# Turning the delta-rule outputs through vector-engine block transposes and a DRAM round trip instead of tensor-engine transposes, with the scheduling guards around that step removed

A Trainium2 kernel in Tile, reviewed for correctness before it was run.

## The reference

~~~python
import jax, jax.numpy as jnp
from jax import lax
import numpy as np
D_MODEL = 2048
BATCH = 1
SEQ = 256
DEPTH = 1
GDN_HEADS = 8
GDN_HEAD_DIM = 128
GDN_WIDTH = GDN_HEADS * GDN_HEAD_DIM
CONV_WIDTH = 4
GDN_CHUNK = 64
MOBA_HEADS = 8
MOBA_HEAD_DIM = 128
MOBA_WIDTH = MOBA_HEADS * MOBA_HEAD_DIM
MOBA_BLOCK = 256
MOBA_TOPK = 3
MOBA_QCHUNK = 128
NORM_EPS = 1e-6
NEG_INF = -1e30
SPLITS = (3 * GDN_WIDTH, GDN_WIDTH, GDN_HEADS, GDN_HEADS, 3 * MOBA_WIDTH, MOBA_WIDTH, D_MODEL, D_MODEL)
IN_WIDTH = 3 * GDN_WIDTH + GDN_WIDTH + 2 * GDN_HEADS + 3 * MOBA_WIDTH + MOBA_WIDTH + 2 * D_MODEL
kernel_name = "hybrid_gdn_moba_gated_merge"
def rms_norm(x, w):
    xf = x.astype(jnp.float32)
    y = xf * lax.rsqrt(jnp.mean(xf * xf, axis=-1, keepdims=True) + NORM_EPS)
    return (y * w.astype(jnp.float32)).astype(x.dtype)
def l2_normalize(x):
    return x * lax.rsqrt(jnp.sum(x * x, axis=-1, keepdims=True) + NORM_EPS)
def causal_depthwise_conv(x, w):
    K = w.shape[0]
    S = x.shape[1]
    xp = jnp.pad(x, ((0, 0), (K - 1, 0), (0, 0)))
    out = w[0] * xp[:, 0:S]
    for j in range(1, K):
        out = out + w[j] * xp[:, j:j + S]
    return out
def gated_delta_rule(q, k, v, beta, g):
    B, H, S, dk = q.shape
    dv = v.shape[-1]
    C = GDN_CHUNK
    N = S // C
    q = q * (dk ** -0.5)
    q = q.reshape(B, H, N, C, dk)
    k = k.reshape(B, H, N, C, dk)
    v = v.reshape(B, H, N, C, dv)
    beta = beta.reshape(B, H, N, C)
    g = jnp.cumsum(g.reshape(B, H, N, C), axis=-1)
    kb = k * beta[..., None]
    vb = v * beta[..., None]
    incl = jnp.tril(jnp.ones((C, C), dtype=bool))
    strict = jnp.tril(jnp.ones((C, C), dtype=bool), -1)
    decay = jnp.exp(jnp.where(incl, g[..., :, None] - g[..., None, :], NEG_INF))
    L = jnp.where(strict, jnp.einsum('bhnid,bhnjd->bhnij', kb, k) * decay, 0.0)
    eye = jnp.eye(C, dtype=jnp.float32)
    T = lax.linalg.triangular_solve(L + eye, jnp.broadcast_to(eye, L.shape), left_side=True, lower=True)
    u = jnp.einsum('bhnij,bhnje->bhnie', T, vb)
    w = jnp.einsum('bhnij,bhnjd->bhnid', T, kb * jnp.exp(g)[..., None])
    intra = jnp.where(incl, jnp.einsum('bhnid,bhnjd->bhnij', q, k) * decay, 0.0)
    qg = q * jnp.exp(g)[..., None]
    kdec = k * jnp.exp(g[..., -1:] - g)[..., None]
    g_last = jnp.exp(g[..., -1])
    xs = (jnp.moveaxis(qg, 2, 0), jnp.moveaxis(kdec, 2, 0), jnp.moveaxis(u, 2, 0),
          jnp.moveaxis(w, 2, 0), jnp.moveaxis(intra, 2, 0), jnp.moveaxis(g_last, 2, 0))
    def step(state, inp):
        qg_i, kd_i, u_i, w_i, a_i, gl_i = inp
        v_new = u_i - jnp.einsum('bhcd,bhde->bhce', w_i, state)
        o = jnp.einsum('bhcd,bhde->bhce', qg_i, state) + jnp.einsum('bhij,bhje->bhie', a_i, v_new)
        state = state * gl_i[..., None, None] + jnp.einsum('bhcd,bhce->bhde', kd_i, v_new)
        return state, o
    state0 = jnp.zeros((B, H, dk, dv), jnp.float32)
    _, o = lax.scan(step, state0, xs)
    return jnp.moveaxis(o, 0, 2).reshape(B, H, S, dv)
def moba_attention(q, k, v):
    B, S, H, d = q.shape
    NB = -(-S // MOBA_BLOCK)
    S_pad = NB * MOBA_BLOCK
    QC = MOBA_QCHUNK
    NQ = S // QC
    k_sel = min(MOBA_TOPK, NB)
    pad = ((0, 0), (0, S_pad - S), (0, 0), (0, 0))
    kp = jnp.pad(k, pad).reshape(B, NB, MOBA_BLOCK, H, d).transpose(0, 3, 1, 2, 4)
    vp = jnp.pad(v, pad).reshape(B, NB, MOBA_BLOCK, H, d).transpose(0, 3, 1, 2, 4)
    kmean = jnp.mean(kp.astype(jnp.float32), axis=3)
    qh = q.transpose(0, 2, 1, 3)
    gate = jnp.einsum('bhsd,bhnd->bhsn', qh.astype(jnp.float32), kmean)
    q_blk = jnp.arange(S) // MOBA_BLOCK
    fully_past = jnp.arange(NB)[None, :] < q_blk[:, None]
    gate = jnp.where(fully_past, gate, NEG_INF)
    _, idx = lax.top_k(gate, k_sel)
    q_steps = qh.reshape(B, H, NQ, QC, d).transpose(0, 2, 1, 3, 4).reshape(B * NQ, H, QC, d)
    idx_steps = idx.reshape(B, H, NQ, QC, k_sel).transpose(0, 2, 1, 3, 4).reshape(B * NQ, H, QC, k_sel)
    b_ids = jnp.repeat(jnp.arange(B, dtype=jnp.int32), NQ)
    c_ids = jnp.tile(jnp.arange(NQ, dtype=jnp.int32), B)
    scale = MOBA_HEAD_DIM ** -0.5
    hh = jnp.arange(H)[:, None, None]
    def step(args):
        qc, ic, b, c = args
        kb = kp[b]
        vb = vp[b]
        kg = kb[hh, ic]
        vg = vb[hh, ic]
        own = (c * QC) // MOBA_BLOCK
        ko = lax.dynamic_index_in_dim(kb, own, axis=1, keepdims=False)
        vo = lax.dynamic_index_in_dim(vb, own, axis=1, keepdims=False)
        s_past = jnp.einsum('hqd,hqjpd->hqjp', qc, kg, preferred_element_type=jnp.float32)
        s_past = s_past.reshape(H, QC, k_sel * MOBA_BLOCK)
        s_own = jnp.einsum('hqd,hpd->hqp', qc, ko, preferred_element_type=jnp.float32)
        t_abs = c * QC + jnp.arange(QC)
        slot_ok = jnp.arange(k_sel)[None, :] < (t_abs // MOBA_BLOCK)[:, None]
        slot_ok = jnp.broadcast_to(slot_ok[:, :, None], (QC, k_sel, MOBA_BLOCK)).reshape(QC, k_sel * MOBA_BLOCK)
        own_ok = (own * MOBA_BLOCK + jnp.arange(MOBA_BLOCK))[None, :] <= t_abs[:, None]
        mask = jnp.concatenate([slot_ok, own_ok], axis=-1)[None]
        s = jnp.concatenate([s_past, s_own], axis=-1) * scale
        p = jax.nn.softmax(jnp.where(mask, s, NEG_INF), axis=-1).astype(vg.dtype)
        p_past = p[..., :k_sel * MOBA_BLOCK].reshape(H, QC, k_sel, MOBA_BLOCK)
        p_own = p[..., k_sel * MOBA_BLOCK:]
        return (jnp.einsum('hqjp,hqjpd->hqd', p_past, vg)
                + jnp.einsum('hqp,hpd->hqd', p_own, vo))
    o = lax.map(step, (q_steps, idx_steps, b_ids, c_ids))
    return o.reshape(B, NQ, H, QC, d).transpose(0, 1, 3, 2, 4).reshape(B, S, H * d)
def hybrid_mixer(h, w_in, conv_w, a_log, dt_bias, gdn_norm_w, w_branch_a, w_branch_b, w_out):
    B, S, _ = h.shape
    proj = h @ w_in
    offsets = []
    acc = 0
    for n in SPLITS[:-1]:
        acc += n
        offsets.append(acc)
    gdn_qkv, gdn_z, gdn_b, gdn_a, moba_qkv, moba_z, gate_a, gate_b = jnp.split(proj, offsets, axis=-1)
    qkv = jax.nn.silu(causal_depthwise_conv(gdn_qkv, conv_w)).astype(jnp.float32)
    qa, ka, va = jnp.split(qkv, 3, axis=-1)
    to_heads = lambda t: t.reshape(B, S, GDN_HEADS, GDN_HEAD_DIM).transpose(0, 2, 1, 3)
    qa, ka, va = l2_normalize(to_heads(qa)), l2_normalize(to_heads(ka)), to_heads(va)
    beta = jax.nn.sigmoid(gdn_b.astype(jnp.float32)).transpose(0, 2, 1)
    g = (-jnp.exp(a_log.astype(jnp.float32))
         * jax.nn.softplus(gdn_a.astype(jnp.float32) + dt_bias.astype(jnp.float32))).transpose(0, 2, 1)
    oa = gated_delta_rule(qa, ka, va, beta, g).transpose(0, 2, 1, 3)
    oa = oa * lax.rsqrt(jnp.mean(oa * oa, axis=-1, keepdims=True) + NORM_EPS)
    za = gdn_z.astype(jnp.float32).reshape(B, S, GDN_HEADS, GDN_HEAD_DIM)
    oa = (oa * gdn_norm_w.astype(jnp.float32) * jax.nn.silu(za)).reshape(B, S, GDN_WIDTH).astype(h.dtype)
    u_a = oa @ w_branch_a
    qb, kb, vb = jnp.split(moba_qkv, 3, axis=-1)
    to_mh = lambda t: t.reshape(B, S, MOBA_HEADS, MOBA_HEAD_DIM)
    ob = moba_attention(to_mh(qb), to_mh(kb), to_mh(vb)).astype(h.dtype)
    ob = ob * jax.nn.silu(moba_z)
    u_b = ob @ w_branch_b
    merged = jax.nn.sigmoid(gate_a) * u_a + jax.nn.sigmoid(gate_b) * u_b
    return merged @ w_out
def setup_inputs(seed: int = 0) -> dict:
    key = jax.random.key(seed)
    ks = jax.random.split(key, 12)
    f32 = jnp.float32
    x = jax.random.normal(ks[0], (BATCH, SEQ, D_MODEL), f32)
    pre_norm_w = 1.0 + 0.05 * jax.random.normal(ks[1], (DEPTH, D_MODEL), f32)
    w_in = jax.random.normal(ks[2], (DEPTH, D_MODEL, IN_WIDTH), f32) * (D_MODEL ** -0.5)
    conv_w = jax.random.normal(ks[3], (DEPTH, CONV_WIDTH, 3 * GDN_WIDTH), f32) * (CONV_WIDTH ** -0.5)
    a_log = jnp.log(jax.random.uniform(ks[4], (DEPTH, GDN_HEADS), f32, minval=1.0, maxval=16.0))
    dt = jnp.exp(jax.random.uniform(ks[5], (DEPTH, GDN_HEADS), f32, minval=np.log(1e-3), maxval=np.log(1e-1)))
    dt_bias = dt + jnp.log(-jnp.expm1(-dt))
    gdn_norm_w = 1.0 + 0.05 * jax.random.normal(ks[6], (DEPTH, GDN_HEAD_DIM), f32)
    w_branch_a = jax.random.normal(ks[7], (DEPTH, GDN_WIDTH, D_MODEL), f32) * (GDN_WIDTH ** -0.5)
    w_branch_b = jax.random.normal(ks[8], (DEPTH, MOBA_WIDTH, D_MODEL), f32) * (MOBA_WIDTH ** -0.5)
    w_out = jax.random.normal(ks[9], (DEPTH, D_MODEL, D_MODEL), f32) * (D_MODEL ** -0.5)
    post_norm_w = 1.0 + 0.05 * jax.random.normal(ks[10], (DEPTH, D_MODEL), f32)
    return {"x": x, "pre_norm_w": pre_norm_w, "w_in": w_in, "conv_w": conv_w, "a_log": a_log,
            "dt_bias": dt_bias, "gdn_norm_w": gdn_norm_w, "w_branch_a": w_branch_a,
            "w_branch_b": w_branch_b, "w_out": w_out, "post_norm_w": post_norm_w}
def reference(x, pre_norm_w, w_in, conv_w, a_log, dt_bias, gdn_norm_w, w_branch_a, w_branch_b, w_out, post_norm_w):
    for l in range(DEPTH):
        h = rms_norm(x, pre_norm_w[l])
        y = hybrid_mixer(h, w_in[l], conv_w[l], a_log[l], dt_bias[l], gdn_norm_w[l],
                         w_branch_a[l], w_branch_b[l], w_out[l])
        x = x + rms_norm(y, post_norm_w[l])
    return x
_drawn_inputs = setup_inputs
def setup_inputs(seed=0):
    import zlib
    import numpy as np
    out = dict(_drawn_inputs(seed))
    spreads = {}
    factors = {}
    for name, (base, spread) in spreads.items():
        noise = np.random.default_rng([zlib.crc32(name.encode()), seed]).standard_normal(out[name].shape)
        drawn = base * np.exp(spread * noise) if base else spread * noise
        out[name] = __import__('jax').numpy.asarray(drawn.astype(out[name].dtype))
    for name, factor in factors.items():
        out[name] = (out[name] * factor).astype(out[name].dtype)
    return out
~~~

## The kernel before

This version passed the check below.

Parts that the change does not touch are left out, as marked.

~~~python
from contextlib import ExitStack
import concourse.bass as bass
import concourse.tile as tile
from concourse import mybir
from concourse.masks import make_identity
from concourse._compat import with_exitstack
F32 = mybir.dt.float32
F32R = mybir.dt.float32r
BF16 = mybir.dt.bfloat16
AF = mybir.ActivationFunctionType
ALU = mybir.AluOpType
AX = mybir.AxisListType
P = 128
EPS = 1e-6
NEG = -1e30
WARM = 2
WARM2 = 1
STATS = 1, 2, 4, 5
PG_WAIT = 3.5
PGT_WAIT = 1
D_WAIT = 6.5
SC_WAIT = 4
T_WAIT = (5, 4, 4, 4)
M_WAIT = 2
W_WAIT = 5
L_WAIT = 6
LC_WAIT = 5.5
INV = (0.56, 2)
SLOW = 8
V_WAIT1 = 3
V_WAIT2 = 6
SV_WAIT = 1
OS_WAIT = 3
A_WAIT1 = 1.5
A_WAIT2 = 1.5
A_WAIT3 = 5
A_WAIT4 = 1
G_WAIT = (4, 5)
ORDER = (
    "q0 mv0 zg0 q1 kq2 kq3 zg1 v0 v1 v2 ga0 zm0 zm1 mv1 v3 mk0 mk1 mk2 mk3 ga1 ga2 ua0 ua1"
).split()
class Halves:
    def __init__(self, *halves):
        self.halves = halves
    def __getitem__(self, i):
        p, k, *rest = i
        n = self.halves[0].shape[1]
        first = k.start if isinstance(k, slice) else k
        o = first // n * n
        k = slice(k.start - o, k.stop - o) if isinstance(k, slice) else k - o
        return self.halves[first // n][(p, k, *rest)]
class Queue:
# ... lines 53 to 57 left out
    def tick(self):
        self.wait -= 0.5
        while self.items and self.wait <= 1e-6:
            try:
                self.wait += next(self.items[0])
            except StopIteration:
                self.items.pop(0)
        if not self.items:
            self.wait = 0.0
    def drain(self):
        while self.items:
            self.tick()
@with_exitstack
# ... lines 71 to 85 left out
):
    nc = tc.nc
    B, S, D = x.shape
    NT = S // P
    KT = D // P
    H = a_log.shape[1]
    HD = gdn_norm_w.shape[1]
    GW = H * HD
    NTAP = conv_w.shape[1]
# ... lines 95 to 101 left out
    CQ, CK, CV, CZ = 0, GW, 2 * GW, 3 * GW
    CMQ = 4 * GW + 2 * H
    CMK, CMV, CMZ = CMQ + GW, CMQ + 2 * GW, CMQ + 3 * GW
    CGA = CMQ + 4 * GW
    CGB = CGA + D
    cst = ctx.enter_context(tc.tile_pool(name="cst", bufs=1))
    big = ctx.enter_context(tc.tile_pool(name="big", bufs=1))
    wraw = ctx.enter_context(tc.tile_pool(name="wraw", bufs=3))
    wspl = ctx.enter_context(tc.tile_pool(name="wspl", bufs=3))
    wk = ctx.enter_context(tc.tile_pool(name="wk", bufs=2))
    dram = ctx.enter_context(tc.tile_pool(name="dram", bufs=1, space=bass.MemoryType.DRAM))
    early = ExitStack()
    wf = early.enter_context(tc.tile_pool(name="wf", bufs=8))
    acc = ctx.enter_context(tc.tile_pool(name="acc", bufs=4, space=bass.MemoryType.PSUM))
    aux = ctx.enter_context(tc.tile_pool(name="aux", bufs=4, space=bass.MemoryType.PSUM))
    def acc_tile(name):
        return acc.tile([P, 512], F32, tag="acc", name=name)
    def aux_tile(name):
        return aux.tile([P, 512], F32, tag="aux", name=name)
    gq, vq, mq = Queue(), Queue(), Queue()
    aq, bq = Queue(), Queue()
    after = [0]
    extra = []
    held = []
    def tick():
        after[0] -= 0.5
        for q in (gq, vq, mq, *(() if held else (aq, bq)), *extra):
            q.tick()
    pin = tc.keep_in_program_order
    def mm(*args, **kwargs):
        return pin(nc.tensor.matmul(*args, **kwargs))
    def tr(*args):
        return pin(nc.tensor.transpose(*args))
    NCV = 3 * GW // P
    nba = 2 * H
    ZG = (0, 348, 696, GW + nba)
    ZW, ZBA = ZG[3] - ZG[2], GW - ZG[2]
    nrow = cst.tile([KT, P], F32, name="nrow")
    rawk = [big.tile([P, KT // 2, 512], F32, tag=f"g{i}", name=f"rawf_k{i}") for i in range(2)]
    ones = cst.tile([P, P], F32, name="ones")
    nc.vector.memset(ones, 1.0)
    warm = aux_tile("warm")
    for i in range(WARM):
        mm(warm[:, :P], ones, ones, start=True, stop=True)
    pfirst = [acc_tile(f"a_k0_{m}") for m in range(4)]
    zeros = rawk[1][:, KT // 2 - 1]
    nc.vector.memset(zeros, 0.0)
    mm(pfirst[0], ones, zeros, start=True, stop=False)
    nc.scalar.dma_start(rawk[0][:, 0, :P], w_in[:P, CK : CK + P])
    nc.scalar.dma_start(nrow, pre_norm_w.rearrange("o (k p) -> (o k) p", p=P))
    prow = big.tile([P, P], F32, tag="ga", name="prow")
    xall = big.tile([P, NT, D], F32, tag="u1", name="x")
    xs = [xall[:, t, :] for t in range(NT)]
    for c in range(KT // 2):
        for t in range(NT):
            cs = slice(c * 256, (c + 1) * 256)
            nc.sync.dma_start(xs[t][:, cs], xf[t * P : (t + 1) * P, cs])
        for k in range(2 * c, 2 * c + 2):
            c0 = 0 if k else P
            nc.sync.dma_start(rawk[k // 8][:, k % 8, c0:], w_in[k * P : (k + 1) * P, CK + c0 : CK + 512])
    ident = cst.tile([P, P], F32, name="ident")
    make_identity(nc, ident)
    rstd = cst.tile([P, NT], F32, name="rstd")
    epst = cst.tile([P, 1], F32, name="epst")
    nc.vector.memset(epst, EPS)
    pin(nc.scalar.copy(rstd, epst.to_broadcast([P, NT])))
    nc.vector.memset(prow, 0.0)
    nc.sync.dma_start(prow[0 : NTAP * NCV, :], conv_w.rearrange("o t (m p) -> (o t m) p", p=P))
    nc.sync.dma_start(prow[NTAP * NCV : NTAP * NCV + 1, :], gdn_norm_w)
    adrow = cst.tile([1, nba], F32, name="adrow")
    nc.sync.dma_start(adrow[:, :H], a_log)
    nc.sync.dma_start(adrow[:, H:], dt_bias)
    mask_t = cst.tile([P, P], F32, name="mask_t")
# ... lines 175 to 178 left out
    tri_u = cst.tile([P, P], F32, name="tri_u")
# ... lines 180 to 183 left out
    mask_m = cst.tile([P, 2 * P], F32, name="mask_m")
# ... lines 185 to 194 left out
    xps = [cst.tile([P, NTAP - 1 + S], F32, name=f"xp_{i}") for i in range(3)]
# ... lines 196 to 199 left out
    def split(raw, shape, name):
        splits[0] += 1
        pool = fourth[0] if fourth and splits[0] % 4 == 0 else wspl
        hi = pool.tile(shape, F32R, tag="hi", name=f"hi_{name}")
        lo = pool.tile(shape, F32R, tag="lo", name=f"lo_{name}")
        nc.scalar.copy(hi, raw)
        nc.vector.tensor_tensor(lo, raw, hi.bitcast(F32), op=ALU.subtract)
        return hi, lo
    ncol = cst.tile([P, KT], F32, name="ncol")
    hT = Halves(*(big.tile([P, KT // 2, 2 * S], F32R, tag=f"hT{i}", name=f"hT_{i}") for i in range(2)))
    ssx = cst.tile([P, NT, 4], F32, name="ssx")
    def turn(c):
        pts = [aux_tile(f"hTp_{c}_{i}") for i in range(1 if c else 2)]
        pts = [pts[0][:, :S], pts[-1][:, S:]]
        for k in range(2):
            for t in range(NT):
                f = (2 * c + k) * P
                tr(pts[k][:, t * P : (t + 1) * P], xs[t][:, f : f + P], ident)
        return pts
    def turned(c, pt):
        hi = wspl.tile([P, 2, 512], F32R, tag="hi", name=f"hi_k0_{c}")
        lo = wspl.tile([P, 2, 512], F32R, tag="lo", name=f"lo_k0_{c}")
        for i in range(2):
            k = 2 * c + i
            pr, raw = pt[i], rawk[k // 8][:, k % 8]
            begin = 0 if k else P
            if k == 0:
                pin(nc.scalar.copy(hi[:, i, :P], raw[:, :P]))
                pin(nc.vector.tensor_tensor(lo[:, i, :P], raw[:, :P], hi[:, i, :P].bitcast(F32), op=ALU.subtract))
            pin(nc.scalar.activation(hT[:, k, :S], pr, AF.Copy, scale=ncol[:, k : k + 1]))
            pin(nc.scalar.copy(hi[:, i, begin:], raw[:, begin:]))
            pin(
                nc.vector.scalar_tensor_tensor(
                    hT[:, k, S:], pr, ncol[:, k : k + 1], hT[:, k, :S].bitcast(F32), op0=ALU.mult, op1=ALU.subtract
                )
            )
            pin(
                nc.vector.tensor_tensor(
                    lo[:, i, begin:], raw[:, begin:], hi[:, i, begin:].bitcast(F32), op=ALU.subtract
                )
            )
            parts.append((hi[:, i], lo[:, i]))
    def stats(c):
        cs = slice(c * 512, (c + 1) * 512)
        for t in range(NT):
            j0 = wk.tile([P, 512], BF16, tag="jy", name=f"jx_{c}_{t}")
            if t == 0:
                pin(nc.scalar.activation(j0, xs[t][:, cs], AF.Square, accum_out=ssx[:, t, c : c + 1]))
            else:
                pin(
                    nc.vector.scalar_tensor_tensor(
# ... lines 251 to 253 left out
    nrstd = cst.tile([P, NT], F32, name="nrstd")
    qscale = cst.tile([P, NT], F32, name="qscale")
    dgs = [wf.tile([P, P], F32, tag="f256", name=f"dg_{t}") for t in range(NT)]
    def root():
        pin(nc.scalar.activation(rstd, rstd, AF.Sqrt, bias=epst, scale=1.0 / D))
    def factors():
        pin(nc.vector.reciprocal(rstd, rstd))
        pin(nc.vector.tensor_scalar_mul(nrstd, rstd, -1.0))
        pin(nc.vector.tensor_scalar_mul(qscale, rstd, float(HD) ** -0.5))
        for t in range(NT):
            pin(nc.vector.tensor_scalar_mul(dgs[t], ident, rstd[:, t : t + 1]))
    parts = []
    def first_products(k, part):
        for m in range(4):
            ms, pt = slice(m * P, (m + 1) * P), pfirst[m]
            if (k, m) == (0, 0):
                if part == 0:
# ... lines 271 to 274 left out
            elif part == 0:
                mm(pt, parts[k][0][:, ms], hT[:, k, :], start=(k == 0), stop=False)
            else:
                mm(pt[:, :S], parts[k][1][:, ms], hT[:, k, :S], start=False, stop=(k == KT - 1))
    pnc = aux_tile("pnc")
    tr(pnc[:, :KT], nrow, ident[:KT, :KT])
    pin(nc.vector.tensor_copy(ncol, pnc[:, :KT]))
    pt = turn(0)
    for i in range(WARM2):
        mm(warm[:, :P], ones, ones, start=True, stop=True)
    turned(0, pt)
    for c in range(KT // 2):
        for i, part in ((0, 0), (0, 1), (1, 0), (1, 1)):
            if (i, part) == ((1, 0), (0, 1), (0, 0), (0, 1))[min(c, 3)] and 2 * c + 2 < KT:
                if c < 3 or c % 2:
                    pts = [turn(c + 1 + j) for j in range(1 if c < 3 else 2)]
                if c == STATS[-1] + 1:
                    factors()
# ... lines 293 to 300 left out
    rrow = cst.tile([P, S], F32, name="rrow")
# ... lines 302 to 305 left out
    pcol = cst.tile([P, P], F32, name="pcol")
# ... lines 307 to 310 left out
    nad = cst.tile([P, nba], F32, name="nad")
    nc.vector.tensor_copy(nad, pcp[:, P : P + nba])
    na, dtb = nad[:, :H], nad[:, H:]
    def proj_t(col, name):
        pts = [acc_tile(f"a_{name}_{m}") for m in range(2)]
        for kb in range(2):
            raw = wraw.tile([P, 8, 256], F32, tag="raw", name=f"raw_{name}_{kb}")
# ... lines 318 to 333 left out
    def proj_n(w, col, stat, nk, name, width=512, bank=acc_tile):
        pts = [bank(f"a_{name}_{t}")[:, :width] for t in range(NT)]
        for kb in range(nk // 4):
            raw = wraw.tile([P, 4, width], F32, tag="raw", name=f"raw_{name}_{kb}")
# ... lines 338 to 350 left out
    beta = cst.tile([P, NT, H], F32, name="beta")
    gcol = cst.tile([P, NT, H], F32, name="gcol")
    gx = cst.tile([P, H], F32, name="gx")
    dec = big.tile([P, H, 3 * P], F32, tag="u1", name="dec")
# ... lines 355 to 357 left out
    def decays():
        pbt = [pt[:, ZBA:ZW] for pt in pzg]
        zz = cst.tile([P, NT, H], F32, name="zz")
        sp = cst.tile([P, NT, H], F32, name="sp")
# ... lines 362 to 391 left out
        grs = cst.tile([nba, P], F32, name="grs")
        nc.vector.tensor_copy(grs, pgt[0:nba, :P])
        g_d = dram.tile([nba, P], F32, name="g_d")
        nc.gpsimd.dma_start(g_d, grs)
        grow = big.tile([P, NT, H, P], F32, tag="z0", name="grow")
# ... lines 397 to 421 left out
        one = wk.tile([P, 2], F32, tag="mx", name="one")
        pin(nc.vector.memset(one, 1.0))
        identity.append(big.tile([P, 16, 64], F32, tag="tv", name="tv"))
# ... lines 425 to 440 left out
    def halves(pt, name):
        y = wf.tile([P, S], F32, tag="f256", name=f"y_{name}")
# ... lines 443 to 458 left out
    HG = H // 2
    gsl, gvt = [], []
    for g in range(2):
        gt = big.tile([P, HG * 6 * P + NT * HG * P], F32, tag=f"g{g}", name=f"gdn_{g}")
# ... lines 463 to 468 left out
    nrm = cst.tile([P, 2, NT, H], F32, name="nrm")
    ssk, ssq = nrm[:, 0], nrm[:, 1]
    cj = cst.tile([P, NT, H], F32, name="cj")
    sk = cst.tile([P, NT, H], F32, name="sk")
    ssoo = cst.tile([P, NT, H], F32, name="ssoo")
    fo = cst.tile([P, NT, H], F32, name="fo")
    l_d = dram.tile([4, H, 64, 64], F32, name="l_d")
    t_d = dram.tile([4, H, 64, 64], F32, name="t_d")
    sc_left = [H]
    def score_pair(h, kT, qT):
        kqs = []
        for m in range(2):
            kq = big.tile([P, 2, 2 * S], F32R, tag=("tt", "tw")[m], name=f"kq_{h + m}")
# ... lines 482 to 491 left out
        for m in range(2):
            for t in range(NT):
                i = 2 * m + t
                jq = wk.tile([P, P], BF16, tag="jq", name=f"jq_{h + m}_{t}")
# ... lines 496 to 506 left out
    def scores(h, kq):
# ... lines 508 to 513 left out
        jk = wk.tile([P, P], BF16, tag="jk", name=f"jk_{h}")
# ... lines 515 to 551 left out
    def zm_tile():
        assert not decaying
        return big.tile([P, H // 2, NT, 2 * P], F32, tag="z0", name="zm")
    z_tiles = {
        "zg": lazily(lambda: big.tile([P, NT, GW], F32, tag="z2", name="zg")),
# ... lines 557 to 590 left out
    def inverse():
        lc = big.tile([P, 64, 64], F32, tag="u1", name="lc")
        (tv,) = identity
        tw = big.tile([P, 16, 64], F32, tag="tw", name="tw")
        rows = [slice(16 * r, 16 * r + 16) for r in range(4)]
        yield 0.5
        for js in rows:
            nc.gpsimd.dma_start(lc[0:32, js], l_d.rearrange("b h j i -> (b h) j i")[:, js])
        def copy(r, g):
            pin(nc.scalar.copy(lc[32 * g : 32 * g + 32, rows[r]], lc[0:32, rows[r]]))
        yield LC_WAIT
# ... lines 602 to 625 left out
        for t, tag in enumerate(("tt", "tw")):
            tl = big.tile([P, H, P], F32, tag=tag, name=f"inv_{t}")
# ... lines 628 to 634 left out
        tmp = big.tile([P, NT, H, 64], F32, tag="tv", name="tmp")
        def blocks(name):
            pts = [aux_tile(f"{name}_{t}") for t in range(NT)]
            return [pt.rearrange("p (h c) -> p h c", h=H) for pt in pts]
# ... lines 639 to 656 left out
    def moved(blocks, back, name, writer=nc.gpsimd):
        n = blocks.shape[1] // 4
        d = dram.tile([4, P, n], F32, name=f"{name}_d")
        pin(writer.dma_start(d.rearrange("i (r j) x -> (i r) (j x)", j=4), blocks))
        pin(nc.gpsimd.dma_start(back.rearrange("p (i x) -> p i x", i=4), d.rearrange("i k x -> k i x")))
    def v_tok(h, vTs):
        yield V_WAIT1
        tl = big.tile([P, 2, 4 * P], F32, tag="tt", name=f"vx_{h}")
# ... lines 665 to 691 left out
    ga_ = big.tile([P, D // 512, NT, 512], F32, tag="ga", name="ga")
# ... lines 693 to 695 left out
    def free_tile(shape, dtype, tag, name):
        gq.drain()
        return big.tile(shape, dtype, tag=tag, name=name)
# ... lines 699 to 750 left out
    def load(w, h, c, name):
        raw = wraw.tile([P, 4, 512], F32, tag="raw", name=f"raw_{name}{c}_{h}")
        nc.sync.dma_start(raw, w[h * 512 : (h + 1) * 512, c * 512 : (c + 1) * 512].rearrange("(k p) c -> p k c", p=P))
        return raw
    def seven(quarter, s_, tq, w, c, banks, name, fill=lambda i: None, done=lambda b: None):
# ... lines 756 to 759 left out
        while not (formed and s_):
            for q in (dq, sq, iq, wq, mq):
                q.tick()
        product([s_[0]], tq[0], [c12], [True], f"{name}p5")
        nc.scalar.copy(c11, c21)
        product([s_[1]], tq[1], [c21], [False], f"{name}p6")
        dq.add(steps(lambda: nc.scalar.copy(s5, c12), lambda: nc.vector.tensor_tensor(c12, s5, c21, op=ALU.subtract)))
        nc.gpsimd.dma_start(tq[1], block(w, c, 1, 0), accum_op=ALU.add)
        fill(1)
        dq.drain()
        product([quarter(0, 1)], load(w, 1, c, name), [c11], [False], f"{name}p2")
        product([s_[2]], tq[2], [c21], [False], f"{name}p7")
        dq.add(steps(lambda: nc.vector.tensor_tensor(c22, s5, c21, op=ALU.subtract), lambda: done(c11)))
        fill(2)
        product([s_[3]], load(w, 1, c + 1, name), [c12], [False], f"{name}p3")
        dq.drain()
        dq.add(steps(lambda: done(c12), lambda: done(c22)))
# ... lines 777 to 779 left out
    dq = Queue()
    extra.append(dq)
    def steps(*fs):
        for f in fs:
# ... lines 784 to 788 left out
    def branch_pair(i):
        c = 2 * i
        while not oas:
            sq.tick()
            gq.tick()
        if i:
            bq.drain()
        if not fourth:
            aq.drain()
            early.close()
            fourth.append(ctx.enter_context(tc.tile_pool(name="wx", bufs=1)))
# ... lines 800 to 805 left out
        def beside(j):
            if j == 3:
                if i == 0:
                    z = [z_tile(k, "ua2") for k in range(3)]
                    prepare(z, wa, 2, (0, 1, 2))
                else:
                    gb23 = gb_tile()[:, 2:4].rearrange("p c t n -> p (c t) n")
                    prepare((gb23, z_tile(0, "ub"), z_tile(2, "ub")), wb, 0, (0, 2, 1))
# ... lines 814 to 817 left out
    def gate_beside(n, g, col):
        quarter = quarters(hT)
        pts = [aux_tile(f"a_{n}{g}_{t}") for t in range(NT)]
        def gate(h):
            raw = load(w_in[:, col : col + D], h, g, n)
            product([quarter(0, h), quarter(1, h)], raw, pts, [h == 0] * 2, f"{n}{g}_{h}")
            if h == 3:
                for t in range(NT):
                    nc.scalar.activation(gate_place(n, g, t), pts[t], AF.Sigmoid, scale=rstd[:, t : t + 1])
        return gate
    def z_tile(i, name):
        return big.tile([P, 4, 512], F32, tag=f"z{i}", name=f"tq_{name}_{i}")
    iq = Queue()
    extra.append(iq)
    ob_sums = []
    def sum_tiles(name):
        tls = [big.tile([P, 2, 4, P], F32R, tag=tg, name=f"{name}_{tg}") for tg in ("tt", "tw", "tv")]
        last = [wk.tile([P, 4, P], F32R, tag="s", name=f"{name}4_{p}") for p in ("hi", "lo")]
        return [tl[:, 0] for tl in tls] + last[:1], [tl[:, 1] for tl in tls] + last[1:]
    def input_sums():
        hi, lo = sum_tiles("obs")
        l = big.tile([P, 4, 4, P], F32, tag="z1", name="obs_f")
        l = [l[:, i] for i in range(4)]
# ... lines 841 to 844 left out
        def less(o, a, b):
            nc.vector.tensor_tensor(l[o], l[a], l[b], op=ALU.subtract)
        def part(i):
            nc.scalar.copy(hi[i], l[i])
            nc.vector.tensor_tensor(lo[i], l[i], hi[i].bitcast(F32), op=ALU.subtract)
        yield 2
        whole(2, 1, 0)
# ... lines 852 to 867 left out
        part(3)
        ob_sums.extend(zip(hi, lo))
    def solve():
        oT = big.tile([P, H, 2 * S], F32R, tag="u1", name="oaT")
        oaT[0] = oT
        def step(t, which):
            for g in range(2):
                ps = aux_tile(f"sv_{t}_{which}_{g}")
                p3 = ps.rearrange("p (h e) -> p h e", e=P)
                for hh in range(4):
                    h = g * 4 + hh
                    o_ = slice(hh * P, (hh + 1) * P)
                    w = inv[t][:, h, :] if which == 0 else sl(h)[:, P : 2 * P]
                    mm(ps[:, o_], w, vt(0 if which else t, h), start=True, stop=True)
                if which == 0:
                    nc.scalar.copy(gvt[g][:, t], p3)
                else:
                    nc.vector.tensor_tensor(gvt[g][:, 1], gvt[g][:, 1], p3, op=ALU.subtract)
        def normed(t, oz):
            pso = [aux_tile(f"so_{t}_{g}") for g in range(2)]
            for g, ps in enumerate(pso):
                for hh in range(4):
                    h = g * 4 + hh
                    o_ = slice(hh * P, (hh + 1) * P)
                    if t == 0:
                        mm(ps[:, o_], sl(h)[:, 2 * P : 3 * P], vt(0, h), start=True, stop=True)
                    else:
                        mm(ps[:, o_], sl(h)[:, 3 * P : 4 * P], vt(0, h), start=True, stop=False)
                        mm(ps[:, o_], sl(h)[:, 5 * P : 6 * P], vt(1, h), start=False, stop=True)
            for g, ps in enumerate(pso):
                for hh in range(4):
                    h = g * 4 + hh
                    jq = wk.tile([P, P], BF16, tag="jq", name=f"jo_{t}_{h}")
                    nc.scalar.activation(
                        jq, ps[:, hh * P : (hh + 1) * P], AF.Square, accum_out=ssoo[:, t, h : h + 1]
                    )
                yield 0.5
# ... lines 905 to 912 left out
            for g in range(2):
                for hh in range(4):
                    h = g * 4 + hh
                    nc.vector.scalar_tensor_tensor(
                        oz[:, g, hh, :],
                        pso[g][:, hh * P : (hh + 1) * P],
                        fo[:, t, h : h + 1],
                        zg()[:, t, h * P : (h + 1) * P],
                        op0=ALU.mult,
                        op1=ALU.mult,
                    )
                yield 0.5
        gn = pcol[:, NTAP * NCV : NTAP * NCV + 1]
        def halved(hi, lo, p3):
            nc.scalar.activation(hi, p3, AF.Copy, scale=gn)
            nc.vector.scalar_tensor_tensor(lo, p3, gn, hi.bitcast(F32), op0=ALU.mult, op1=ALU.subtract)
        def turned_outputs(ozs):
            a = {}
            for t in (1, 0):
                for g in range(2):
                    pt = aux_tile(f"ot_{t}_{g}")
                    for hh in range(4):
                        tr(pt[:, hh * P : (hh + 1) * P], ozs[t][:, g, hh, :], ident)
                    a[t, g] = pt.rearrange("p (h n) -> p h n", n=P)
            for t in (1, 0):
                for g in range(2):
                    ks = slice(4 * g, 4 * g + 4)
                    halved(oT[:, ks, t * P : (t + 1) * P], oT[:, ks, S + t * P : S + (t + 1) * P], a[t, g])
                yield 1
            oa_f = big.tile([P, 2, 4, P], F32, tag="tv", name="oa_f")
            x, y = (oa_f[:, i] for i in range(2))
            nc.scalar.copy(x, a[1, 1])
            nc.vector.tensor_tensor(a[1, 1], a[1, 0], x, op=ALU.subtract)
            nc.scalar.copy(y, a[0, 0])
            nc.vector.tensor_tensor(a[0, 0], a[1, 1], y, op=ALU.subtract)
            nc.scalar.copy(x, a[0, 0])
            yield 1
            nc.vector.tensor_tensor(a[0, 1], a[0, 1], x, op=ALU.add)
            nc.vector.tensor_tensor(a[1, 0], y, a[1, 0], op=ALU.subtract)
            yield 1
            sums = [None] * 4
            for i, o, tag in ((0, (1, 1), "tt"), (1, (0, 0), "tw"), (3, (0, 1), None), (2, (1, 0), "tv")):
                if tag:
                    tl = big.tile([P, 2, 4, P], F32R, tag=tag, name=f"oas_{i}")
                    sums[i] = tl[:, 0], tl[:, 1]
                else:
                    sums[i] = [wk.tile([P, 4, P], F32R, tag="s", name=f"oas_{i}_{n}") for n in ("hi", "lo")]
                halved(*sums[i], a[o])
                yield 1
            oas.extend(sums)
        while vq.items or v_left[0]:
            yield 1
        for t, which in ((0, 0), (0, 1), (1, 0)):
            step(t, which)
            yield SV_WAIT
        ozs = [big.tile([P, 2, HG, P], F32, tag=tg, name=f"oz_{t}") for t, tg in enumerate(("tv", "tw"))]
        for t in range(NT):
            yield from normed(t, ozs[t])
        obs.append(big.tile([P, H, 2 * S], F32R, tag="g0", name="obT"))
        tg = big.tile([P, 2, 4, 512], F32, tag="g1", name="tq_g")
        tz = big.tile([P, 4, 512], F32, tag="z2", name="tq_z")
        tq = tg[:, 0], tg[:, 1], tz
        prepare(tq, wa, 0, (0, 2, 1))
        yield OS_WAIT
        while attended[0] < H:
            yield 0.5
        held.append(True)
        yield from turned_outputs(ozs)
        held.pop()
    mv = big.tile([P, NT, GW], F32, tag="z1", name="mv")
    def attention_values(c):
        pts = proj_n(w_in, CMV + c * 512, hT, KT, f"mv{c}")
        for t in range(NT):
            nc.scalar.activation(mv[:, t, c * 512 : (c + 1) * 512], pts[t], AF.Copy, scale=rstd[:, t : t + 1])
    attended = [0]
    def attend(h, qTs, kTs):
        yield A_WAIT1
        ss, mxs, sms = [], [], []
        for m in range(2):
            qT, kT = qTs[m], kTs[m]
            ps = aux_tile(f"ms_{h + m}")
            mm(ps[:, 0:P], qT[:, :P], kT[:, :P], start=True, stop=True)
            mm(ps[:, P : 3 * P], qT[:, P:], kT, start=True, stop=True)
            s = wk.tile([P, 3 * P], F32, tag="s", name=f"s_{h + m}")
            mx = wk.tile([P, 2], F32, tag="mx", name=f"mx_{h + m}")
            sm = wk.tile([P, 2], F32, tag="sm", name=f"sm_{h + m}")
            nc.vector.scalar_tensor_tensor(
# ... lines 1000 to 1003 left out
            )
            nc.vector.tensor_reduce(mx[:, 0:1], s[:, 0:P], axis=AX.X, op=ALU.max, negate=True)
            nc.vector.tensor_reduce(mx[:, 1:2], s[:, P:], axis=AX.X, op=ALU.max, negate=True)
            nc.scalar.activation(s[:, 0:P], s[:, 0:P], AF.Exp, bias=mx[:, 0:1], accum_out=sm[:, 0:1])
            nc.scalar.activation(s[:, P:], s[:, P:], AF.Exp, bias=mx[:, 1:2], accum_out=sm[:, 1:2])
# ... lines 1009 to 1011 left out
        yield A_WAIT2
        for s, sm in zip(ss, sms):
            nc.scalar.activation(s[:, 0:P], s[:, 0:P], AF.Copy, scale=sm[:, 0:1])
            nc.scalar.activation(s[:, P:], s[:, P:], AF.Copy, scale=sm[:, 1:2])
        yield 0.5
        blocks = spare[:, : 6 * P]
        to = blocks.rearrange("p (i m b r) -> p m b i r", i=4, m=2, b=3)
        for m in range(2):
            pin(nc.vector.transpose(to[:, m], ss[m].rearrange("p (b c i) -> p b i c", b=3, i=4)))
        back = wk.tile([P, 6 * P], F32, tag="pT", bufs=1, name=f"pT_{h}")
        moved(blocks, back, f"pT_{h}", nc.scalar)
        pT = back.rearrange("p (j m b r) -> p m b j r", j=4, m=2, b=3)
        attended[0] += 2
        yield A_WAIT3
        gate = zm()[:, h // 2].rearrange("p t x -> p (t x)").rearrange("p (j m t r) -> p m t j r", j=4, m=2, t=NT)
        for m in range(2):
            po = aux_tile(f"po_{h + m}")
            hc = slice((h + m) * P, (h + m + 1) * P)
            mm(po[:, :S], mv[:, 0, hc], pT[:, m, 0:2], start=True, stop=False)
            mm(po[:, P:S], mv[:, 1, hc], pT[:, m, 2], start=False, stop=True)
            nc.vector.tensor_tensor(
                gate[:, m], po[:, :S].rearrange("p (t j r) -> p t j r", t=NT, j=4), gate[:, m], op=ALU.mult
            )
        bq.add(split_attention(h, gate))
    def split_attention(h, om):
        yield A_WAIT4
        while not obs:
            yield 0.5
        obT = obs[0]
        for m in range(2):
            hi, lo = (obT[:, h + m, c0 : c0 + S].rearrange("p (t j r) -> p t j r", t=NT, j=4) for c0 in (0, S))
            nc.scalar.copy(hi, om[:, m])
            nc.vector.tensor_tensor(lo, om[:, m], hi.bitcast(F32), op=ALU.subtract)
        yield 0.5
    zq = Queue()
    extra.append(zq)
    def turned_gate(p):
        yield G_WAIT[p > 0]
        blocks = ga_[:, 2, p % 2]
        to = blocks.rearrange("p (i m t r) -> p t m i r", i=4, m=2, t=NT)
        x = zm()[:, p]
        for t in range(NT):
            pin(nc.vector.transpose(to[:, t], x[:, t].rearrange("p (m c i) -> p m i c", m=2, i=4)))
        moved(blocks, x.rearrange("p t x -> p (t x)"), f"zm_{p}")
    def attention(p):
        h = 2 * p
        pq = proj_t(CMQ + h * P, f"mq{h}")
        qTs = [halves(pq[m], f"mq{h + m}") for m in range(2)]
        pk = proj_t(CMK + h * P, f"mk{h}")
        kTs = [halves(pk[m], f"mk{h + m}") for m in range(2)]
        for m in range(2):
            nc.vector.tensor_tensor(kTs[m], kTs[m], rrow, op=ALU.mult)
        aq.add(attend(h, qTs, kTs))
    merged = []
    wq = Queue()
    extra.append(wq)
    def weighted(c, pb, wait=1):
        yield wait
# ... lines 1070 to 1078 left out
    for m in range(4):
        kTs[m // 2].append(halves(pfirst[m], f"k{m}"))
    pzg = proj_n(w_in, CZ + ZG[2], hT, KT, "zg2", ZW, aux_tile)
    late.append(lambda: silu_out("zg", ZG[2], GW, pzg))
    gq.add(decays())
    for m in range(4):
        conv_silu(kTs[m // 2][m % 2], H + m, late)
    for blk in ORDER:
# ... lines 1087 to 1100 left out
        elif n == "ua":
            branch_pair(c)
        else:
            sigmoid_gate(n, {"ga": CGA, "gb": CGB}[n], c)
    gq.drain()
    def ready(cond):
        while not cond():
            for q in (dq, sq, iq, wq, mq):
                q.tick()
    sigmoid_gate("gb", CGB, 1)
# ... lines 1111 to 1123 left out
    mT = [big.tile([P, KT // 2, 2 * S], F32R, tag="u1", name="mT_0")]
    SH, SL = sum_tiles("sum")
# ... lines 1126 to 1129 left out
    def merge(c):
        while c not in merged:
            yield 0.5
        yield M_WAIT
        p3s = []
        for t in range(NT):
            pt = aux_tile(f"mt_{c}_{t}")
            for q in range(4):
                tr(pt[:, q * P : (q + 1) * P], ga(c, t)[:, q * P : (q + 1) * P], ident)
            p3s.append(pt.rearrange("p (k n) -> p k n", n=P))
        for t, p3 in enumerate(p3s):
            ks = slice(4 * (c % 2), 4 * (c % 2) + 4)
            hi = mT[c // 2][:, ks, t * P : (t + 1) * P]
            lo = mT[c // 2][:, ks, S + t * P : S + (t + 1) * P]
            nc.scalar.copy(hi, p3)
            nc.vector.tensor_tensor(lo, p3, hi.bitcast(F32), op=ALU.subtract)
            if c == 0:
                nc.scalar.copy(sf[t], p3)
            yield 0.5
        turned_blocks.append(c)
        if c == 1:
            nc.vector.tensor_tensor(sf[2], sf[1], p3s[1], op=ALU.subtract)
            yield 0.5
            nc.vector.tensor_tensor(sf[3], sf[2], sf[0], op=ALU.subtract)
            yield 0.5
            nc.vector.tensor_tensor(sf[1], sf[0], sf[1], op=ALU.subtract)
            yield 0.5
            nc.vector.tensor_tensor(sf[0], p3s[0], sf[3], op=ALU.add)
            for i, j in enumerate((2, 3, 1, 0)):
                yield 1
                nc.scalar.copy(SH[i], sf[j])
                nc.vector.tensor_tensor(SL[i], sf[j], SH[i].bitcast(F32), op=ALU.subtract)
            y_sums.extend(zip(SH, SL))
    for c in range(2):
        mq.add(merge(c))
    branch(2)
    sigmoid_gate("gb", CGB, 3)
    root = wk.tile([P, 1], F32, tag="rstd", name="root")
    pin(nc.scalar.activation(root, epst, AF.Sqrt))
    while not merged[1:]:
        wq.tick()
    mT.append(big.tile([P, KT // 2, 2 * S], F32R, tag="hT0", name="mT_1"))
    mq.add(merge(2))
    first_half, second_half = quarters(mT[0]), quarters(mT[1])
    banks = [acc_tile(f"a_y0_{n}") for n in ("11", "12", "21", "22")]
    pb = [aux_tile(f"a_ub3_{t}") for t in range(NT)]
    def beside_first(i):
        if i < 2:
            product([ob(0, i), ob(1, i)], load(wb, i, 3, "ub"), pb, [i == 0] * 2, f"ub3_{i}")
        if i == 1:
            wq.add(weighted(3, pb))
            mq.add(merge(3))
            spare = big.tile([P, 2, 4, 512], F32, tag="hT1", name="tq_y2")
            ga01 = ga_[:, 0:2].rearrange("p c t n -> p (c t) n")
            tq_next.extend((spare[:, 0], ga01, spare[:, 1]))
            fetch(tq_next, wo, 2, (0, 2, 1))
    tq_next = []
    seven(first_half, y_sums, tqs[-1], wo, 0, banks, "y", fill=beside_first)
    postw = big.tile([P, D], F32, tag="z2", name="postw")
    nc.gpsimd.dma_start(postw, post_norm_w.broadcast_to([P, D]))
    yw = [big.tile([P, D], F32, tag=f"z{1 - t}", name=f"yw_{t}") for t in range(NT)]
    ssy_ = cst.tile([P, NT, 4], F32, name="ssy")
    ssy = [ssy_[:, t] for t in range(NT)]
    def weigh(c, t, pt, i=None, c0=0, width=512):
        jy = wk.tile([P, 512], BF16, tag="jy", name=f"jy_{c}_{t}_{c0}")[:, :width]
        cs = slice(c * 512 + c0, c * 512 + c0 + width)
        i = c if i is None else i
        pin(nc.scalar.activation(jy, pt, AF.Square, accum_out=ssy[t][:, i : i + 1]))
        pin(nc.vector.tensor_tensor(yw[t][:, cs], pt, postw[:, cs], op=ALU.mult))
    def so_far(t, first=None):
        rb = wk.tile([P, 2], F32, tag="mx", name=f"rb_{t}_{first is None}")[:, 0:1]
        if first is None:
            pin(nc.vector.tensor_reduce(rb, ssy[t][:, 0:3], axis=AX.X, op=ALU.add))
            pin(nc.vector.tensor_scalar(rb, rb, 1.0 / D, EPS, op0=ALU.mult, op1=ALU.add))
        else:
            pin(nc.vector.scalar_tensor_tensor(rb, ssy[t][:, 0:1], 1.0 / D, first, op0=ALU.mult, op1=ALU.add))
        return rb
    def finish(t, rb):
        rs = wk.tile([P, 1], F32, tag="rstd", name=f"rs_{t}")
        pin(nc.scalar.activation(rs, ssy[t][:, 3:4], AF.Sqrt, bias=rb, scale=1.0 / D))
        pin(nc.vector.reciprocal(rs, rs))
        begin = 0
        for i, (c0, c1) in enumerate(((0, 128), (128, 640), (640, 1216), (1216, 1792), (1792, D))):
            cs = slice(c0, c1)
            pin(
                nc.vector.scalar_tensor_tensor(
# ... lines 1216 to 1225 left out
    def last_parts(kb):
        raw = load(wo, kb, 3, "y")
        tl = big.tile([P, 2, 2, 2, 512], F32R, tag=("g0", "hT1")[kb - 2], name=f"keep_{kb}")
# ... lines 1229 to 1250 left out
    hx = big.tile([P, NT, D], F32, tag="u1", name="hx")
# ... lines 1252 to 1279 left out
_INS = ["x", "pre_norm_w", "w_in", "conv_w", "a_log", "dt_bias", "gdn_norm_w", "w_branch_a", "w_branch_b", "w_out", "post_norm_w"]
_OUTS = [((1, 256, 2048), "float32")]
def kernel(**inputs):
# ... lines 1283 to 1289 left out
    for name in _INS:
        a = _np.ascontiguousarray(inputs[name])
        arrays[f"in_{name}_dram"] = a
        args.append(nc.dram_tensor(f"in_{name}_dram", a.shape, _mybir.dt.from_np(a.dtype), kind="ExternalInput").ap())
    for i, (shape, dtype) in enumerate(_OUTS):
        dt = _mybir.dt.from_np(_np.dtype(dtype))
        args.append(nc.dram_tensor(f"out_{i}_dram", shape, dt, kind="ExternalOutput").ap())
# ... lines 1297 to 1302 left out
~~~

## The change

The normalised delta-rule outputs need channels on partitions before the branch projection. The change makes that turn with 32x32 vector transposes and `moved`, a write to DRAM and a read back, landing in the still unused gate storage `ga_[:, 1]` and `ga_[:, 2]`. No tensor-engine transposes and no PSUM banks are needed, so the attention queues need not be held and the step need not wait for attention to finish. The last gate turn moves to `spare`, with its own wait, so that it stays clear of `backs`.

~~~diff
--- before.py
+++ after.py
@@ -34,9 +34,9 @@
 A_WAIT1 = 1.5
 A_WAIT2 = 1.5
 A_WAIT3 = 5
 A_WAIT4 = 1
-G_WAIT = (4, 5)
+G_WAIT = (4, 5, 5, 7)
 ORDER = (
     "q0 mv0 zg0 q1 kq2 kq3 zg1 v0 v1 v2 ga0 zm0 zm1 mv1 v3 mk0 mk1 mk2 mk3 ga1 ga2 ua0 ua1"
 ).split()
 class Halves:
@@ -121,12 +121,11 @@
     gq, vq, mq = Queue(), Queue(), Queue()
     aq, bq = Queue(), Queue()
     after = [0]
     extra = []
-    held = []
     def tick():
         after[0] -= 0.5
-        for q in (gq, vq, mq, *(() if held else (aq, bq)), *extra):
+        for q in (gq, vq, mq, aq, bq, *extra):
             q.tick()
     pin = tc.keep_in_program_order
     def mm(*args, **kwargs):
         return pin(nc.tensor.matmul(*args, **kwargs))
@@ -923,33 +922,36 @@
                     )
                 yield 0.5
         gn = pcol[:, NTAP * NCV : NTAP * NCV + 1]
         def halved(hi, lo, p3):
-            nc.scalar.activation(hi, p3, AF.Copy, scale=gn)
-            nc.vector.scalar_tensor_tensor(lo, p3, gn, hi.bitcast(F32), op0=ALU.mult, op1=ALU.subtract)
-        def turned_outputs(ozs):
+            hi, lo = (x.rearrange("p h (i y) -> p h i y", i=4) for x in (hi, lo))
+            nc.scalar.copy(hi, p3)
+            nc.vector.tensor_tensor(lo, p3, hi.bitcast(F32), op=ALU.subtract)
+        backs = [ga_[:, 1 + t].rearrange("p t n -> p (t n)") for t in range(NT)]
+        def turned(t, oz):
+            blocks = big.tile([P, H * P], F32, tag=("tt", "tv")[t], name=f"ot_{t}")
+            to = blocks.rearrange("p (j h y) -> p j h y", j=4, h=H)
+            for g in range(2):
+                hs = slice(g * HG, (g + 1) * HG)
+                pin(nc.vector.transpose(to[:, :, hs], oz[:, g].rearrange("p h (r j) -> p j h r", j=4)))
+            moved(blocks, backs[t], f"ot_{t}", nc.scalar)
+        def turned_outputs():
             a = {}
-            for t in (1, 0):
+            for t in range(NT):
+                nc.scalar.activation(backs[t], backs[t], AF.Copy, scale=gn)
+                whole_t = backs[t].rearrange("p (i h y) -> p h i y", i=4, h=H)
                 for g in range(2):
-                    pt = aux_tile(f"ot_{t}_{g}")
-                    for hh in range(4):
-                        tr(pt[:, hh * P : (hh + 1) * P], ozs[t][:, g, hh, :], ident)
-                    a[t, g] = pt.rearrange("p (h n) -> p h n", n=P)
-            for t in (1, 0):
+                    a[t, g] = whole_t[:, g * HG : (g + 1) * HG]
+            for t in range(NT):
                 for g in range(2):
                     ks = slice(4 * g, 4 * g + 4)
                     halved(oT[:, ks, t * P : (t + 1) * P], oT[:, ks, S + t * P : S + (t + 1) * P], a[t, g])
-                yield 1
-            oa_f = big.tile([P, 2, 4, P], F32, tag="tv", name="oa_f")
-            x, y = (oa_f[:, i] for i in range(2))
-            nc.scalar.copy(x, a[1, 1])
-            nc.vector.tensor_tensor(a[1, 1], a[1, 0], x, op=ALU.subtract)
-            nc.scalar.copy(y, a[0, 0])
-            nc.vector.tensor_tensor(a[0, 0], a[1, 1], y, op=ALU.subtract)
-            nc.scalar.copy(x, a[0, 0])
+                    yield 0.5
+            nc.vector.tensor_tensor(a[1, 1], a[1, 0], a[1, 1], op=ALU.subtract)
+            nc.vector.tensor_tensor(a[1, 0], a[0, 0], a[1, 0], op=ALU.subtract)
             yield 1
-            nc.vector.tensor_tensor(a[0, 1], a[0, 1], x, op=ALU.add)
-            nc.vector.tensor_tensor(a[1, 0], y, a[1, 0], op=ALU.subtract)
+            nc.vector.tensor_tensor(a[0, 0], a[1, 1], a[0, 0], op=ALU.subtract)
+            nc.vector.tensor_tensor(a[0, 1], a[0, 1], a[0, 0], op=ALU.add)
             yield 1
             sums = [None] * 4
             for i, o, tag in ((0, (1, 1), "tt"), (1, (0, 0), "tw"), (3, (0, 1), None), (2, (1, 0), "tv")):
                 if tag:
@@ -967,25 +969,21 @@
             yield SV_WAIT
         ozs = [big.tile([P, 2, HG, P], F32, tag=tg, name=f"oz_{t}") for t, tg in enumerate(("tv", "tw"))]
         for t in range(NT):
             yield from normed(t, ozs[t])
+            turned(t, ozs[t])
         obs.append(big.tile([P, H, 2 * S], F32R, tag="g0", name="obT"))
         tg = big.tile([P, 2, 4, 512], F32, tag="g1", name="tq_g")
         tz = big.tile([P, 4, 512], F32, tag="z2", name="tq_z")
         tq = tg[:, 0], tg[:, 1], tz
         prepare(tq, wa, 0, (0, 2, 1))
         yield OS_WAIT
-        while attended[0] < H:
-            yield 0.5
-        held.append(True)
-        yield from turned_outputs(ozs)
-        held.pop()
+        yield from turned_outputs()
     mv = big.tile([P, NT, GW], F32, tag="z1", name="mv")
     def attention_values(c):
         pts = proj_n(w_in, CMV + c * 512, hT, KT, f"mv{c}")
         for t in range(NT):
             nc.scalar.activation(mv[:, t, c * 512 : (c + 1) * 512], pts[t], AF.Copy, scale=rstd[:, t : t + 1])
-    attended = [0]
     def attend(h, qTs, kTs):
         yield A_WAIT1
         ss, mxs, sms = [], [], []
         for m in range(2):
@@ -1020,9 +1018,8 @@
             pin(nc.vector.transpose(to[:, m], ss[m].rearrange("p (b c i) -> p b i c", b=3, i=4)))
         back = wk.tile([P, 6 * P], F32, tag="pT", bufs=1, name=f"pT_{h}")
         moved(blocks, back, f"pT_{h}", nc.scalar)
         pT = back.rearrange("p (j m b r) -> p m b j r", j=4, m=2, b=3)
-        attended[0] += 2
         yield A_WAIT3
         gate = zm()[:, h // 2].rearrange("p t x -> p (t x)").rearrange("p (j m t r) -> p m t j r", j=4, m=2, t=NT)
         for m in range(2):
             po = aux_tile(f"po_{h + m}")
@@ -1045,10 +1042,10 @@
         yield 0.5
     zq = Queue()
     extra.append(zq)
     def turned_gate(p):
-        yield G_WAIT[p > 0]
-        blocks = ga_[:, 2, p % 2]
+        yield G_WAIT[p]
+        blocks = ga_[:, 2, p % 2] if p < 3 else spare[:, : 4 * P]
         to = blocks.rearrange("p (i m t r) -> p t m i r", i=4, m=2, t=NT)
         x = zm()[:, p]
         for t in range(NT):
             pin(nc.vector.transpose(to[:, t], x[:, t].rearrange("p (m c i) -> p m i c", m=2, i=4)))
~~~

## The check

The check is the build for the chip, then a run in the instruction-level simulator with its race detector on. The run must end, and the outputs must be finite and agree with the reference within bounds. The ways it can end:

A. it passes
B. a data race: two accesses to the same memory (SBUF, PSUM or DRAM) that nothing orders, a PSUM bank conflict among them
C. a semaphore race: a wait that different increments can meet, or an increment or clear that is not ordered with a wait and can change what the wait sees
D. deadlock or hang: instructions wait on each other for ever, whether the build finds the cycle, the simulator stops, or the run times out
E. NaN or inf turns up in an output or on the way
F. wrong values: finite, but they differ from the reference by more than the check allows
G. a read of memory that was never written or still holds another tile's data, or an access out of bounds
H. the build refuses the kernel: no space, an operand or instruction that the hardware rules do not allow, or a check of the builder such as low-precision accumulation
I. the chip stops the program with an error

## The review, before the run

**Layout: safe.** `turned` makes `to[32i+r, j, h, y] = oz[32i+y, h, 4r+j]`. In `moved`, n = 1024/4 = 256 = H*32, and `back[4r+j, i*256+x] = blocks[32i+r, j*256+x]`. So `backs[t][channel, i, h, y]` is token 32i+y of head h, and `"p (i h y) -> p h i y"` reads exactly that. Every element of `backs[t]` is written before it is read.

**Arithmetic: safe.** The old order gave a11 = a10-a11, a00 = a11-a00, a01 += a00, and a10 = old a00 - a10. The new order computes a10 before it overwrites a00, so the four sums are the same. Scaling by `gn` once beforehand commutes with linear sums. The hi/lo split is the usual one, and its 4-D views match in shape.

**Slots tt, tw, tv: safe.** `inv_0` (tt) and `inv_1` (tw) are last read in `step`, before `ot_0` and `oz_1`. `ot_1` takes tv after `oz_0` was read by `turned(0, ...)`. `oas_0`, `oas_1` and `oas_2` then follow `ot_0`, `oz_1` and `ot_1`. None of these closes a cycle.

**PSUM: safe.** The step no longer holds four aux banks, so dropping `held` is right as far as banks go.

**`ga_` as scratch: doubtful.** `turned_gate` with p < 3 writes `ga_[:, 2]`, and blocks ga1 and ga2 later write their gates to rows 1 and 2. Tile orders accesses by code order, so an overlap would give wrong numbers rather than a race. `turned_outputs` must finish its reads of `ga_[:, 1]` before ga1 stores its gate, so the design needs them to come before the end of the ga1 block.

**wk tag "s": least trust.** The pool is `bufs=2`, so tag "s" has two slots.
- `attend` takes both: `s = wk.tile([P, 3 * P], F32, tag="s", ...)` for m = 0 and 1.
- `turned_outputs` also takes both, for sum 3: `wk.tile([P, 4, P], F32R, tag="s", name=f"oas_{i}_{n}") for n in ("hi", "lo")`.
- The `oas_3` pair stays live until the products of ua0 and ua1, which come after every mk block.

The old code had `while attended[0] < H: yield 0.5`, and `attended` rose just after the transposes, which are the last reads of `s`. That guard kept the `oas_3` pair behind the last `s_7`. It is now gone, and the tag is unchanged.

Timing by the visible waits: after `turned(1, ...)` come OS_WAIT 3, four yields of 0.5, two of 1, and one of 1 after each of sums 0 and 1. `oas_3` is therefore first written about 9 units later. The special case for p = 3 suggests that `backs[1]` is already live when the last gate turns in mk3. `s_6` is written only after all of mk3 plus A_WAIT1 = 1.5. Unless an mk block is shorter than roughly 12 units, `oas_3` comes first in code order.

The resulting cycle:
1. `s_6` needs a slot held by `oas_3`.
2. `oas_3` is released only after the branch product that reads it.
3. That matmul is pinned on the tensor engine behind the `po_6` matmuls, since `branch_pair` runs `aq.drain()` first.
4. `po_6` needs `pT_6`, which needs the transposes of `s_6`.

Nothing can break this, and the build would find it as a deadlock over slots. The tick density inside `proj_t` is not shown. A pass needs `oas_3` to land in the narrow window after `s_7` and before ga1's gate store. A late landing would give wrong values instead.

**DMA and DRAM: safe.** Each `moved` call has its own named DRAM tile, and Tile orders the write before the read back. For p = 3, `spare` is written and sent out in one generator step, as in `attend`, so sharing it only costs a wait.

Chances: A 0.24, B 0.02, C 0.01, D 0.61, E 0.01, F 0.07, G 0.02, H 0.02, I 0.00

Forecast: D

## The result

The version deadlocked.

~~~text
DeadlockException: Deadlock detected!
Tile tq_y2_6149 (needed by I-6150, InstDMACopy from kernel.py::719) is waiting for a slot of tag 'hT1' of pool 'big' (bufs=1); all of that tag's slots are held by hT_1_167.
Tile tq_ua2_1_4875 (needed by I-4878, InstDMACopy from kernel.py::719) is waiting for a slot of tag 'z1' of pool 'big' (bufs=1); all of that tag's slots are held by mv_478.
Tile tq_ua2_0_4874 (needed by I-4877, InstDMACopy from kernel.py::719) is waiting for a slot of tag 'z0' of pool 'big' (bufs=1); all of that tag's slots are held by zm_2662.
Tile tq_ua2_2_4876 (needed by I-4879, InstDMACopy from kernel.py::719) is waiting for a slot of tag 'z2' of pool 'big' (bufs=1); all of that tag's slots are held by tq_z_4063.
Tile gb_5184 (needed by I-5187, InstDMACopy from kernel.py::719) is waiting for a slot of tag 'g1' of pool 'big' (bufs=1); all of that tag's slots are held by tq_g_4062.
Tile s_6_4356 (needed by I-4359, InstTensorScalarPtr from kernel.py::997) is waiting for a slot of tag 's' of pool 'wk' (bufs=2); all of that tag's slots are held by oas_3_hi_4349, oas_3_lo_4350.
Tile hi_ga2_2_1_4578 (needed by I-4580, InstTensorCopy from kernel.py::204) is waiting for a slot of tag 'hi' of pool 'wspl' (bufs=3); all of that tag's slots are held by hi_ga2_1_0_4524, hi_ga2_1_1_4544, hi_ga2_2_0_4562.
Tile raw_ga3_0_4662 (needed by I-4663, InstDMACopy from kernel.py::752) is waiting for a slot of tag 'raw' of pool 'wraw' (bufs=3); all of that tag's slots are held by raw_ga2_2_4560, raw_ga2_3_4594, raw_ua00_0_4640.
If the tiles on a line above must be live at the same time, raise bufs= for their tag or give some of them another tag.
  line 1294, in kernel: with _tile.TileContext(nc) as tc:
~~~

## The repair

A later version passed the same check. Against the failing version:

~~~diff
--- before.py
+++ after.py
@@ -947,19 +947,21 @@
                     halved(oT[:, ks, t * P : (t + 1) * P], oT[:, ks, S + t * P : S + (t + 1) * P], a[t, g])
                     yield 0.5
             nc.vector.tensor_tensor(a[1, 1], a[1, 0], a[1, 1], op=ALU.subtract)
             nc.vector.tensor_tensor(a[1, 0], a[0, 0], a[1, 0], op=ALU.subtract)
             yield 1
             nc.vector.tensor_tensor(a[0, 0], a[1, 1], a[0, 0], op=ALU.subtract)
             nc.vector.tensor_tensor(a[0, 1], a[0, 1], a[0, 0], op=ALU.add)
             yield 1
             sums = [None] * 4
-            for i, o, tag in ((0, (1, 1), "tt"), (1, (0, 0), "tw"), (3, (0, 1), None), (2, (1, 0), "tv")):
+            for i, o, tag in ((0, (1, 1), "tt"), (1, (0, 0), "tw"), (2, (1, 0), "tv"), (3, (0, 1), None)):
+                while not tag and attended[0] < H:
+                    yield 0.5
                 if tag:
                     tl = big.tile([P, 2, 4, P], F32R, tag=tag, name=f"oas_{i}")
                     sums[i] = tl[:, 0], tl[:, 1]
                 else:
                     sums[i] = [wk.tile([P, 4, P], F32R, tag="s", name=f"oas_{i}_{n}") for n in ("hi", "lo")]
                 halved(*sums[i], a[o])
                 yield 1
             oas.extend(sums)
         while vq.items or v_left[0]:
@@ -977,18 +979,19 @@
         tq = tg[:, 0], tg[:, 1], tz
         prepare(tq, wa, 0, (0, 2, 1))
         yield OS_WAIT
         yield from turned_outputs()
     mv = big.tile([P, NT, GW], F32, tag="z1", name="mv")
     def attention_values(c):
         pts = proj_n(w_in, CMV + c * 512, hT, KT, f"mv{c}")
         for t in range(NT):
             nc.scalar.activation(mv[:, t, c * 512 : (c + 1) * 512], pts[t], AF.Copy, scale=rstd[:, t : t + 1])
+    attended = [0]
     def attend(h, qTs, kTs):
         yield A_WAIT1
         ss, mxs, sms = [], [], []
         for m in range(2):
             qT, kT = qTs[m], kTs[m]
             ps = aux_tile(f"ms_{h + m}")
             mm(ps[:, 0:P], qT[:, :P], kT[:, :P], start=True, stop=True)
             mm(ps[:, P : 3 * P], qT[:, P:], kT, start=True, stop=True)
             s = wk.tile([P, 3 * P], F32, tag="s", name=f"s_{h + m}")
@@ -1013,18 +1016,19 @@
             nc.scalar.activation(s[:, P:], s[:, P:], AF.Copy, scale=sm[:, 1:2])
         yield 0.5
         blocks = spare[:, : 6 * P]
         to = blocks.rearrange("p (i m b r) -> p m b i r", i=4, m=2, b=3)
         for m in range(2):
             pin(nc.vector.transpose(to[:, m], ss[m].rearrange("p (b c i) -> p b i c", b=3, i=4)))
         back = wk.tile([P, 6 * P], F32, tag="pT", bufs=1, name=f"pT_{h}")
         moved(blocks, back, f"pT_{h}", nc.scalar)
         pT = back.rearrange("p (j m b r) -> p m b j r", j=4, m=2, b=3)
+        attended[0] += 2
         yield A_WAIT3
         gate = zm()[:, h // 2].rearrange("p t x -> p (t x)").rearrange("p (j m t r) -> p m t j r", j=4, m=2, t=NT)
         for m in range(2):
             po = aux_tile(f"po_{h + m}")
             hc = slice((h + m) * P, (h + m + 1) * P)
             mm(po[:, :S], mv[:, 0, hc], pT[:, m, 0:2], start=True, stop=False)
             mm(po[:, P:S], mv[:, 1, hc], pT[:, m, 2], start=False, stop=True)
             nc.vector.tensor_tensor(
                 gate[:, m], po[:, :S].rearrange("p (t j r) -> p t j r", t=NT, j=4), gate[:, m], op=ALU.mult
~~~

## Which parts matter

Each of these was run through the same check:

- only the part of the repair at lines 986 to 986 (from `def attend(h, qTs, kTs):`) of the failing version: deadlocked, as before
- the repair without its part at lines 956 to 956 (from `for i, o, tag in ((0, (1, 1), "tt"), (1, (0, 0), "tw"), (3, (0, 1), No`) of the failing version: deadlocked, as before

## Why

**The fault.** Tag "s" of pool `wk` has `bufs=2`, and two of the steps that use it here each need both slots at once. `attend` takes them with `s = wk.tile([P, 3 * P], F32, tag="s", name=f"s_{h + m}")` for m = 0 and 1. `turned_outputs` takes them with `wk.tile([P, 4, P], F32R, tag="s", name=f"oas_{i}_{n}")` for hi and lo of sum 3.

Before the change, `while attended[0] < H: yield 0.5` stood in front of `turned_outputs`. `attended[0]` rose by 2 just after each pair's transposes, which are the last reads of `s`. Four pairs make 8, which is H, so the `oas_3` pair came after every `s` tile of `attend`. The change removed the guard, the counter and its increment, but left sum 3 on tag "s".

**How the message comes about.** The tool reports `s_6_4356` waiting for slots "held by oas_3_hi_4349, oas_3_lo_4350". The tile numbers show the `oas_3` pair created shortly before `s_6`. In code order:

1. The `oas_3` pair is written by `halved` and takes both slots.
2. `attend` for h = 6 wants a slot for the first write of `s_6`.
3. The `po_6` matmuls need `pT_6`, which needs the transposes of `s_6`.
4. The branch products read `oas_3`. `branch_pair` runs `aq.drain()` before them, so `po_6` is traced earlier.

`mm` pins matmuls in program order, so the products of step 4 wait behind step 3. Step 3 waits on step 2, and step 2 waits for `oas_3` to be released, which happens only after step 4.

The other lines fit as consequences. `mv` is still to be read by `po_6`, and `zm` by the gate multiply that follows it. `tq_z` and `tq_g` were filled by `prepare(tq, wa, 0, (0, 2, 1))` for the branch products. The raw and hi buffers of `ga2` fit weights whose matmuls are stalled.

**What removes it.** The new line `while not tag and attended[0] < H: yield 0.5` does, together with the counter that feeds it (`attended = [0]` and `attended[0] += 2`). `tag` is None only for sum 3, so only that sum waits. The last readers of `s_6` and `s_7` are then traced before the first write of `oas_3`. That wait now points backwards to work which needs nothing from `oas_3`, so this is a cure.

The runs of parts agree. The counter's definition alone deadlocked, and the repair without the loop part deadlocked, since the counter then holds nothing back. The part with the guard is therefore needed in this repair. By the code, leaving out `attended[0] += 2` would make the guard never end (not run).

The loop part also moves sum 2 ahead of sum 3, so that sum 2 is not held by the guard. The two edits were not run apart, so whether the reordering is needed is not settled.

**What has nothing to do with it.** The repair does not restore `held` or the aux-bank transposes. The vector transposes, `moved`, the `G_WAIT` entries and the use of `spare` for p = 3 stay as they were. The passing run therefore shows that the new layout and its use of `ga_` pass the check in the repaired schedule. For the failing version nothing past the build was tested.

The tags `tt`, `tw` and `tv` appear on no line of the message. Moving the whole guard back in front of `turned_outputs` was not run. It would also delay every read of `backs`, and by the review's reading `ga1` and `ga2` later store their gates in the same rows of `ga_`, so it could give wrong values.

## On a chip

No program came out of the build, so nothing reached a chip. The cycle is a real one in the code's dependencies and not a checker's objection: waits emitted for it could never be met, and the Trainium skill's page "Debugging Trainium Hangs" names an unsatisfiable set of dependencies or semaphore waits as a cause of hangs.

## The review in hindsight

The review was right about both the letter and the cause. The deciding step was to ask what the deleted `while attended[0] < H` had protected besides PSUM banks: "That guard kept the `oas_3` pair behind the last `s_7`. It is now gone, and the tag is unchanged." Its cycle through `oas_3`, the branch product, `po_6` and `s_6` fits the line the tool printed for tag "s", which names `s_6` and the `oas_3` pair.

The one soft place is the timing. The review estimated about 9 units to the first write of `oas_3` and left the length of an mk block open, because the tick density was not printed. The tile numbers, 4349 and 4350 against 4356, show the order it predicted, but with a small gap. The 0.24 left for a pass reflected that open count.

Its other doubt, `ga_` as scratch, was not borne out in the repaired version, which keeps that scratch and passed.

## What to carry to other kernels

When a wait is deleted because one of its reasons has gone, list every tag whose tiles it kept in order, not only the resource the change was about. For each tag shared by two steps, compare `bufs` with the tiles live at once. If the later step's tiles are what the earlier holder's readers wait for, through matmuls kept in program order, the code order of first writes must be guaranteed and not left to tuned waits, unless the tag gets more slots or one step gets a tag of its own. A guard can be narrowed to the one tile that needs it, as the passing repair does for sum 3.
